# A change to a kernel

A Trainium2 kernel in raw Bass. Each change is traced through the code before it is run; then its result is given, and at the end why.

## The inputs

From the reference program:

~~~python
D_MODEL = 1024
BATCH = 1
SEQ = 512
DEPTH = 2
N_MIXERS = 2
SB_HEADS = 16
SB_HEAD_DIM = D_MODEL // SB_HEADS
Q_BLOCK = 128
HG_EXPAND = 128
HG_HEADS = D_MODEL // HG_EXPAND
HG_KEY_DIM = HG_EXPAND
HG_VAL_DIM = D_MODEL // HG_HEADS
HG_CHUNK = 64
D_FF = 4 * D_MODEL
N_SB = (DEPTH + N_MIXERS - 1) // N_MIXERS
N_HG = DEPTH // N_MIXERS
EPS = 1e-6
CHUNK = 64
CONV_K = 4
GLA_HEADS = 4
GLA_DK = 64
GLA_DV = 128
GLA_QK = GLA_HEADS * GLA_DK
GLA_WIDTH = GLA_HEADS * GLA_DV
GLA_GATE_RANK = 16
GLA_GATE_TEMP = 16.0
DIFF_HEADS = 4
DIFF_DH = 64
DIFF_DV = 2 * DIFF_DH
DIFF_QK = DIFF_HEADS * 2 * DIFF_DH
DIFF_WIDTH = DIFF_HEADS * DIFF_DV
MIX_WIDTH = GLA_WIDTH + DIFF_WIDTH
GLA_CONV_WIDTH = 2 * GLA_QK + GLA_WIDTH
SPLIT_SIZES = (GLA_QK, GLA_QK, GLA_WIDTH, GLA_GATE_RANK, GLA_WIDTH,
               DIFF_QK, DIFF_QK, DIFF_WIDTH, DIFF_WIDTH)
IN_WIDTH = 2 * GLA_QK + 2 * GLA_WIDTH + GLA_GATE_RANK + 2 * DIFF_QK + 2 * DIFF_WIDTH
_drawn_inputs = setup_inputs
def setup_inputs(seed=0):
    out = dict(first_inputs(seed))
    for name, value in second_inputs(seed + 1).items():
        if name != "x":
            out[name + "_2"] = value
    return out
def setup_inputs(seed=0):
    import zlib
    import numpy as np
    out = dict(_drawn_inputs(seed))
    spreads = {}
    factors = {'norm_gains': 2.988,
     'sb_q_gain': 8.0,
     'sb_k_gain': 8.0,
     'hg_norm_gain': 8.0,
     'b_ada_2': 3.701,
     'norm_g_2': 8.0,
     'w_gk_2': 3.286,
     'b_gk_2': 8.0,
     'gla_norm_g_2': 8.0,
     'qn_g_2': 8.0,
     'kn_g_2': 8.0,
     'lam_q1_2': 8.0,
     'lam_k1_2': 8.0,
     'lam_q2_2': 6.952,
     'lam_k2_2': 8.0,
     'diff_norm_g_2': 8.0}
    for name, (base, spread) in spreads.items():
        noise = np.random.default_rng([zlib.crc32(name.encode()), seed]).standard_normal(out[name].shape)
        drawn = base * np.exp(spread * noise) if base else spread * noise
        out[name] = __import__('jax').numpy.asarray(drawn.astype(out[name].dtype))
    for name, factor in factors.items():
        out[name] = (out[name] * factor).astype(out[name].dtype)
    return out
~~~

## The kernel

This version passes the check below. Parts that the changes do not touch are left out, as marked.

~~~python
import math
from contextlib import ExitStack
import numpy as np
import concourse.bass as bass
from concourse import mybir
P = 128
SEQ = 512
D_MODEL = 1024
KT = D_MODEL // P
ST = SEQ // P
D_FF = 4 * D_MODEL
FH = D_FF // 2 // P
EPS = 1e-6
LAM_INIT = [0.8 - 0.6 * math.exp(-0.3 * l) for l in range(2)]
NEG = -1e30
FAR = 1e30
DH = 64
PAIRS = D_MODEL // P
HG_HEADS = D_MODEL // P
CHUNK = 64
NCH = SEQ // CHUNK
DIFF_HEADS = 4
GLA_PAIRS = 2
GATE_RANK = 16
MOD_TILES = 3 * KT
F32 = mybir.dt.float32
F32R = mybir.dt.float32r
I32 = mybir.dt.int32
ALU = mybir.AluOpType
# ... lines 30 to 35 stand in the diff
T_HG = T_MLP0 + 2 * (FH + 2 * KT)
T_HG_O = T_HG + 4 * HG_HEADS
T_MLP1 = T_HG_O + KT
T_B2 = T_MLP1 + 2 * (FH + 2 * KT)
B2_TILES = 1 + 6 * GLA_PAIRS + 4 * DIFF_HEADS + KT
T_END = T_B2 + 2 * B2_TILES
RAW = 4
ADA = 3
UPDATES = 8 * KT
GLA_Q, GLA_K, GLA_V, GLA_R, GLA_Z, DIFF_Q, DIFF_K, DIFF_V, DIFF_Z = 0, 256, 512, 1024, 1040, 1552, 2064, 2576, 3088
B2_COLUMNS = [GLA_R]
for _p in range(GLA_PAIRS):
    B2_COLUMNS += [GLA_Q + P * _p, GLA_K + P * _p, GLA_V + 2 * P * _p, GLA_V + 2 * P * _p + P, GLA_Z + 2 * P * _p,
                   GLA_Z + 2 * P * _p + P]
for _h in range(DIFF_HEADS):
    B2_COLUMNS += [m + P * _h for m in (DIFF_Q, DIFF_K, DIFF_V, DIFF_Z)]
M_ONES, M_HEADS, M_ID, M_KEEP = range(4)
N_MATS = M_KEEP + ST
# ... lines 54 to 83 left out
def build_program(nc, stream, ada_w, x_in, vecs_in, mats_in, lvmask_in, wgk_in, y_out):
    with ExitStack() as ctx:
# ... lines 86 to 100 left out
        mats = sb("mats", [P, N_MATS, P], F32)
# ... lines 102 to 108 left out
        with nc.sbuf_tensor("a_hi1", [P, KT, SEQ], F32R) as a_hi1, nc.sbuf_tensor("a_lo1", [P, KT, SEQ], F32R) as a_lo1:
            pass
        scr2 = sb("scr2", [P, 16, SEQ], F32)
# ... lines 112 to 116 left out
        ps_zt = ctx.enter_context(nc.psum_tensor("ps_zt", [P, 4, SEQ], F32))
        ps_z, ps_t = [ps_zt[:, i] for i in range(3)], ps_zt[:, 3]
# ... lines 119 to 125 left out
        tile_used = sem("tile_used")
# ... lines 127 to 146 left out
        def vec(name, k=0):
            return vecs[:, VC[name] + k:VC[name] + k + 1]
# ... lines 149 to 158 left out
        def split_hi(act, t):
            act.wait_ge(raw_in[raw_slot(t)], raw_count(t))
            if t.rep >= 2:
                act.wait_ge(tile_used, t.of(1, -1))
# ... lines 163 to 171 left out
        def split_lo_dve(dve, t):
            dve.wait_ge(whi_ready, t.of(1, 1))
            dve.wait_ge(wlo_ready, t.v)
            nc.vector.tensor_tensor(w_lo[:, t.rep % 2], raw[:, raw_slot(t)], w_hi[:, t.rep % 2].bitcast(F32),
                                    ALU.subtract).then_inc(wlo_ready, 1)
        def gemm(pe, t, o, rhs, kts, first, last, waits=None, free=None):
# ... lines 178 to 193 left out
            if kts[-1][1] == KT - 1:
                ins.then_inc(tile_used, 1)
# ... lines 196 to 203 left out
        def early_hi(act, n, k, gain):
            act.activation(h_hi[:, k], x[:, k], ACT.Copy, scale=gain(k)).then_inc(hhi_ready, 1)
        def early_lo(dve, n, k, gain):
            dve.wait_ge(hhi_ready, KT * n + k + 1)
            nc.vector.scalar_tensor_tensor(h_lo[:, k], x[:, k], gain(k), h_hi[:, k].bitcast(F32), ALU.mult,
                                           ALU.subtract).then_inc(h_ready, 1)
        def rstd_act(act, n, power=-0.5):
            act.wait_ge(nstat_ready, n + 1)
            act.activation(rstd_x, ps_s[:], ACT.Ln, bias=small[:, 0:1], scale=1.0 / D_MODEL).then_inc(nln_done, 1)
            act.wait_ge(nln_done, n + 1)
            act.activation(rstd_x, rstd_x, ACT.Exp, scale=power).then_inc(nrstd_ready, 1)
# ... lines 215 to 220 left out
        def norm_pe(pe, n):
# ... lines 222 to 225 left out
            nc.tensor.matmul(ps_s[:], mats[:, M_ONES], acc[:], start=True, stop=True).then_inc(nstat_ready, 1)
        def norm_act(act, n, shift):
            rstd_act(act, n)
            for k in range(KT):
                act.wait_ge(h_tmp, KT * (n - 4) + k + 1)
                act.activation(h_hi[:, k], tmp_x[k % 2], ACT.Identity, bias=shift(k)).then_inc(hhi_ready, 1)
        def norm_dve(dve, n, gain, shift, tiles_before):
            dve.wait_ge(nrstd_ready, n + 1)
            nc.vector.memset(acc[:], 0.0).then_inc(acc_zero, 1)
            dve.wait_ge(tile_used, tiles_before)
            for k in range(KT):
# ... lines 237 to 239 left out
                nc.vector.scalar_tensor_tensor(tmp_x[k % 2], x[:, k], gain(k), rstd_x, ALU.mult,
                                               ALU.mult).then_inc(h_tmp, 1)
# ... lines 242 to 244 left out
        def lo_part(dve, n, k, shift):
            dve.wait_ge(hhi_ready, KT * n + k + 1)
            hi = h_hi[:, k].bitcast(F32)
            nc.vector.scalar_tensor_tensor(h_lo[:, k], tmp_x[k % 2], shift(k), hi, ALU.add,
                                           ALU.subtract).then_inc(h_ready, 1)
# ... lines 250 to 252 left out
        def resid_dve(dve, t, d, r, q, gate=None, squares=True, down=False, nxt=None):
            dve.wait_ge(tile_used, t.of(1, 1))
            xd, bank = x[:, d.v], ps_g[(d if down else t).rep % 2][:]
            if down:
                dve.wait_ge(x_ready, r.v)
                nc.vector.tensor_tensor(tmp_x[0], bank, rstd_x, ALU.mult).then_inc(scaled, 1)
# ... lines 259 to 262 left out
            else:
                nc.vector.scalar_tensor_tensor(xd, bank, gate(d), xd, ALU.mult, ALU.add).then_inc(x_ready, 1)
# ... lines 265 to 279 left out
        def prologue_act(act):
            c3 = small[:, 16:24]
            act.wait_ge(matr_ready, 3)
            act.activation(c3, c3, ACT.Exp, scale=-1.0).then_inc(csil_act, 1)
            act.wait_ge(csil_act, 1)
            act.activation(c3, c3, ACT.Ln, bias=1.0).then_inc(csil_act, 1)
            act.wait_ge(csil_dve, 1)
            act.activation(c3, small[:, 24:32], ACT.Exp).then_inc(csil_act, 1)
        def blocks(ap, n):
            return ap.rearrange("p (b n) -> p b n", n=n)
        class Unit:
# ... lines 291 to 294 left out
            def act_square(self, act, n, src):
                if n.rep:
                    act.wait_ge(self.stat_ready, n.v)
                act.activation(self.sq, src, ACT.Square).then_inc(self.sq_ready, 1)
# ... lines 299 to 304 left out
            def act_rstd(self, act, n, used, k):
# ... lines 306 to 308 left out
                act.activation(self.rstd, ps_s[:], ACT.Ln, bias=small[:, 0:1],
                               scale=1.0 / self.width).then_inc(self.ln_done, 1)
                act.wait_ge(self.ln_done, n.of(1, 1))
                act.activation(self.rstd, self.rstd, ACT.Exp, scale=-0.5).then_inc(self.rstd_ready, 1)
        class Turn:
            def __init__(self, name, bank):
                self.bank = bank
                self.src_ready, self.turned, self.done = (sem(name + "_src_ready"), sem(name + "_turned"),
                                                          sem(name + "_done"))
            def pe(self, pe, n, src, ready=None, free=None):
                pe.wait_ge(*(ready or (self.src_ready, n.of(1, 1))))
                if n.rep:
                    pe.wait_ge(self.done, n.v)
# ... lines 322 to 327 left out
            def dve(self, dve, n, dst):
                dve.wait_ge(self.turned, n.of(1, 1))
                nc.vector.tensor_copy(dst, self.bank[:]).then_inc(self.done, 1)
        class LogSig:
            def __init__(self, name, buf):
                self.buf = buf
                self.abs_ready, self.exp_done = sem(name + "_abs_ready"), sem(name + "_exp_done")
                self.ln_ready, self.ready = sem(name + "_ln_ready"), sem(name + "_ready")
            def dve_abs(self, dve, n, src):
                if n.rep:
                    dve.wait_ge(self.ready, n.v)
                absolute(self.buf, src).then_inc(self.abs_ready, 1)
            def act(self, act, n):
                act.wait_ge(self.abs_ready, n.of(1, 1))
                act.activation(self.buf, self.buf, ACT.Exp, scale=-1.0).then_inc(self.exp_done, 1)
                act.wait_ge(self.exp_done, n.of(1, 1))
                act.activation(self.buf, self.buf, ACT.Ln, bias=1.0).then_inc(self.ln_ready, 1)
            def dve_min(self, dve, n, src, dst):
                dve.wait_ge(self.ln_ready, n.of(1, 1))
                return nc.vector.scalar_tensor_tensor(dst, src, 0.0, self.buf, ALU.min,
                                                      ALU.subtract).then_inc(self.ready, 1)
# ... lines 349 to 358 left out
        qk_ready, z_ready, abs_ready, e_done, l_ready = (ev("qk_ready"), ev("z_ready"), ev("abs_ready"),
# ... lines 360 to 384 left out
        def att_pv(pe, b):
            pe.wait_ge(wt_second, b.of(ST, ST))
            pe.wait_ge(wt_first, b.of(ST, ST))
            pe.wait_ge(att_turn.done, b.of(1, 1))
# ... lines 389 to 432 left out
        def att_abs_act(act, a, j):
# ... lines 434 to 437 left out
            act.activation(e_b[j][:, :, 0:w], z_bank[Z_SIDE[j]][:, :, 0:w], ACT.Abs).then_inc(abs_ready, 1)
        def att_log_act(act, a, j):
            e = e_b[j][:, :, 0:P * (j + 1)]
            act.wait_ge(abs_ready, unit(a, j, 1))
# ... lines 442 to 569 left out
        def out_act(act, T, R, Q, squares=True, last=False, nxt=None):
# ... lines 571 to 576 left out
        def out_pool(pool, T, last=False):
            for d in range(KT - 2 if last else KT - 1):
                split_lo(pool, At(T + d + 2))
        def out_dve(dve, T, R, Q, gate=None, squares=True, nxt=None, low=False):
# ... lines 581 to 641 left out
        def ffn_act(act, m, T, n, R, Q, nxt=None):
# ... lines 643 to 645 left out
            for half in range(2):
                for quarter in (2 * half, 2 * half + 1):
                    dst = a_hi0 if quarter % 2 == 0 else a_hi1
                    for j in quarter_loop(act, m, quarter):
                        for k in range(4):
# ... lines 651 to 660 left out
                            act.wait_ge(tile_used, t.of(1, 1))
# ... lines 662 to 665 left out
                            act.activation(dst[:, At(k, j, 4).v], r_b[k % 2], ACT.Square).then_inc(ahi_ready, 1)
# ... lines 667 to 689 left out
        def ffn_dve(dve, m, T, n, R, Q, nxt=None):
# ... lines 691 to 693 left out
            for half in range(2):
                for quarter in (2 * half, 2 * half + 1):
                    hi, lo = (a_hi0, a_lo0) if quarter % 2 == 0 else (a_hi1, a_lo1)
                    for j in quarter_loop(dve, m, quarter):
                        for k in range(4):
# ... lines 699 to 704 left out
                            nc.vector.tensor_tensor(s_b[k % 2], r_b[k % 2], r_b[k % 2],
                                                    ALU.mult).then_inc(asq_ready, 1)
                            dve.wait_ge(asq_ready, u.of(1, 1))
                            dve.wait_ge(ahi_ready, u.of(1, 1))
                            nc.vector.tensor_tensor(lo[:, at], s_b[k % 2], hi[:, at].bitcast(F32),
                                                    ALU.subtract).then_inc(a_ready, 1)
# ... lines 711 to 719 left out
            nc.vector.scalar_tensor_tensor(mod[:, m, KT:2 * KT], mod[:, m, KT:2 * KT], 1.0, g, ALU.add,
                                           ALU.mult).then_inc(mod_ready, 1)
# ... lines 722 to 740 left out
        ORDER_HG = [NL - 1] + list(range(NL - 1))
# ... lines 742 to 783 left out
        def hg_pv_pe(pe, a):
            pe.wait_ge(hsel_done, a.of(8, 8))
            pe.wait_ge(hsi_ready, a.of(2, 2))
            pe.wait_ge(h_turn.done, a.of(1, 1))
# ... lines 788 to 829 left out
        def hg_e_act(act, a, l):
            if l == 7:
# ... lines 832 to 834 left out
                act.activation(kl_b[:, 0:SEQ - P], d_b[1][:, 0:SEQ - P], ACT.Exp, scale=-1.0).then_inc(hkp_ready, 1)
                act.activation(eb_b, bb[a.rep % 2], ACT.Exp).then_inc(heb_ready, 1)
# ... lines 837 to 841 left out
            act.activation(blocks(e2_b[l % 2], n), d[:, :, n:2 * n], ACT.Exp).then_inc(he_ready, 1)
            act.wait_ge(hdk_ready, exp_n(a, l))
            act.wait_ge(hlev_ready, a.of(NL, l if l >= 2 else 0))
            act.activation(blocks(kp_b[l % 2], 2 * n)[:, :, 0:n], d[:, :, 0:n], ACT.Exp,
                           scale=-1.0).then_inc(hkp_ready, 1)
        def hg_front_act(act, g, part):
            act.wait_ge(hu_ready, g.of(4, part + 1))
            if g.rep or part:
                act.wait_ge(h_ls.ready, g.of(3, max(part - 1, 0)))
            act.activation(ls_b, u_b[part % 2], ACT.Abs).then_inc(h_ls.abs_ready, 1)
            h_ls.act(act, g.map(3, max(part - 1, 0)))
        def hg_last_act(act, g, part):
            par = g.rep % 2
            if part == 0:
# ... lines 856 to 858 left out
                act.activation(kk[par], kf_b, ACT.Exp).then_inc(hk_ready, 1)
            else:
                dst, done = (qq[par], hqe_ready) if part == 2 else (sg[par], hsg_ready)
                act.wait_ge(h_ls.ready, g.of(3, part))
                act.activation(dst, dst, ACT.Exp).then_inc(done, 1)
        def hg_act(act, g, a, b):
# ... lines 865 to 893 left out
            if a:
                act.wait_ge(hinter_ready, a.of(2, 1))
                act.wait_ge(hpv_ready, a.v)
                act.activation(si_b[:, 0:SEQ], ps_z[2][:], ACT.Copy).then_inc(hsi_ready, 1)
                act.wait_ge(hinter_ready, a.of(2, 2))
                act.activation(si_b[:, SEQ:SEQ + 2 * P], ps_z[0][:, 0:2 * P], ACT.Copy).then_inc(hsi_ready, 1)
        def hg_front_dve(dve, g, part, stage=0):
# ... lines 901 to 903 left out
            if stage == 0:
                dve.wait_ge(tile_used, t.of(1, part + 1))
# ... lines 906 to 911 left out
                elif g.rep:
                    if part == 0:
                        dve.wait_ge(hq_ready, g.v)
                    else:
                        dve.wait_ge(h_ls.ready, g.of(3))
                nc.vector.tensor_tensor(bank, ps_g[part % 2][:], rstd_x, ALU.mult).then_inc(hu_ready, 1)
# ... lines 918 to 923 left out
            if part == 0:
# ... lines 925 to 928 left out
                dve.wait_ge(h_ls.ready, n.of(1, 1))
                nc.vector.tensor_tensor(kf_b, lf_b, bank, ALU.subtract).then_inc(hkf_ready, 1)
# ... lines 931 to 939 left out
                nc.vector.tensor_tensor(cc[par], bb[par], kf_b, ALU.subtract).then_inc(hc_ready, 1)
# ... lines 941 to 947 left out
        def hg_q_dve(dve, g):
            q = qq[g.rep % 2]
            dve.wait_ge(hqe_ready, g.of(1, 1))
            nc.vector.tensor_tensor(q, q, u_b[0], ALU.mult).then_inc(hq_ready, 1)
        def hg_qk_dve(dve, a, l):
            par = a.rep % 2
            if l == 7:
                dve.wait_ge(heb_ready, a.of(1, 1))
                dve.wait_ge(hinter_ready, a.of(2))
                nc.vector.tensor_tensor(qr_b[:, P:SEQ], qq[par][:, P:SEQ], eb_b[:, P:SEQ],
                                        ALU.mult).then_inc(hqr_ready, 1)
                dve.wait_ge(hkp_ready, exp_n(a, 7))
                nc.vector.tensor_scalar(kv_b[:, 0:P], kl_b[:, 0:P], eb_b[:, 2 * P - 1:2 * P], None,
                                        ALU.mult).then_inc(hqr_ready, 1)
                nc.vector.tensor_scalar(kv_b[:, P:2 * P], kl_b[:, P:2 * P], eb_b[:, 3 * P - 1:3 * P], None,
                                        ALU.mult).then_inc(hqr_ready, 1)
                dve.wait_ge(hqr_ready, a.of(4, 2))
                nc.vector.tensor_scalar(kv_b[:, 2 * P:3 * P], kv_b[:, 0:P], eb_b[:, 3 * P - 1:3 * P], None,
                                        ALU.mult).then_inc(hqr_ready, 1)
# ... lines 967 to 972 left out
            nc.vector.tensor_tensor(blocks(qp_b[l % 2], 2 * n)[:, :, n:2 * n], blocks(qq[par], 2 * n)[:, :, n:2 * n],
                                    blocks(e2_b[l % 2], n), ALU.mult).then_inc(hqk_ready, 1)
        def hg_sel_dve(dve, a, n):
# ... lines 976 to 981 left out
            dst, src, mask = blocks(sd_b, P), blocks(ps_z[n % 3][:], P), lvmask[:, ORDER_HG[n]]
            shape = [P, ST, P]
            if n:
                w = LEVELS[ORDER_HG[n]]
                dst, src = (v.rearrange("p i (b n) -> p i b n", n=2 * w)[:, :, :, w:2 * w] for v in (dst, src))
                mask, shape = blocks(mask, 2 * w)[:, :, w:2 * w], [P, ST, P // (2 * w), w]
            nc.vector.copy_predicated(dst, mask.unsqueeze(1).to_broadcast(shape), src).then_inc(hsel_done, 1)
        def hg_dve(dve, g, a, b):
# ... lines 990 to 1003 left out
            if b:
                dve.wait_ge(h_unit.rstd_ready, b.of(1, 1))
                dve.wait_ge(holo_ready, b.v)
                nc.vector.scalar_tensor_tensor(ot_b, ps_o[:], vec("hgg"), hrstd_b, ALU.mult,
                                               ALU.mult).then_inc(hot_ready, 1)
                dve.wait_ge(hot_ready, b.of(1, 1))
                dve.wait_ge(hsg_ready, b.of(1, 1))
                nc.vector.tensor_tensor(ot_b, ot_b, sg[b.rep % 2], ALU.mult).then_inc(hog_ready, 1)
# ... lines 1012 to 1014 left out
            if b:
                dve.wait_ge(hohi_ready, b.of(1, 1))
                nc.vector.tensor_tensor(a_lo0[:, b.v], ot_b, a_hi0[:, b.v].bitcast(F32),
                                        ALU.subtract).then_inc(holo_ready, 1)
# ... lines 1019 to 1038 left out
        def hg_d_pool(pool, a, l):
# ... lines 1040 to 1042 left out
            if l == 7:
                n = SEQ // P - 1
                nc.gpsimd.tensor_tensor(blocks(d[:, 0:n * P], P), blocks(c[:, 0:n * P], P),
                                        b[:, P - 1:n * P:P].unsqueeze(2).to_broadcast([P, n, P]),
                                        ALU.subtract).then_inc(hdk_ready, 1)
                return
            w = LEVELS[l]
            b, c, d = blocks(b, 2 * w), blocks(c, 2 * w), blocks(d, 2 * w)
            ref = b[:, :, w - 1:w].to_broadcast([P, SEQ // (2 * w), w])
            nc.gpsimd.tensor_tensor(d[:, :, w:2 * w], b[:, :, w:2 * w], ref, ALU.subtract).then_inc(hd_ready, 1)
            nc.gpsimd.tensor_tensor(d[:, :, 0:w], c[:, :, 0:w], ref, ALU.subtract).then_inc(hdk_ready, 1)
        def hg_pool(pool, g, a, b):
            for l in EXP_HG:
                if a: hg_d_pool(pool, a, l)
        ITEMS = [("gla", p) for p in range(GLA_PAIRS)] + [("diff", h) for h in range(DIFF_HEADS)]
        FIRST_TILE = {it: 1 + 6 * it[1] if it[0] == "gla" else 1 + 6 * GLA_PAIRS + 4 * it[1] for it in ITEMS}
        OWN = {"gla": {}, "diff": {1: [("evac", 0)], 2: [("stat", "q")], 3: [("evac", 1)], 4: [("stat", "k")],
# ... lines 1060 to 1079 stand in the diff
                                  10: [("olo", 1)]},
                ("diff", "diff"): {0: [("scores", 0)], 1: [("scores", 1)], 2: [("attn", 0), ("scores", 2)],
                                   4: [("attn", 1), ("scores", 3)], 5: [("attn", 2)], 7: [("attn", 3)],
                                   8: [("pv",), ("square", "o")], 9: [("stat", "o")], 10: [("olo", "o")]}}
        LAST, D2, D3 = ITEMS[-1], ITEMS[-2], ITEMS[-1]
        DRAIN = [step for group in (
            (("out", 0, 0, 2),), (("pv", D2), ("square", "o", D2)), (("scores", 1, D3),), (("soft", 0, D3),),
            (("out", 0, 2, 4),), (("attn", 0, D3),), (("ln", 3, D3), ("stat", "o", D2), ("scores", 2, D3)),
            (("evac2", 3, D3), ("exp", 3, D3), ("soft", 1, D3)), (("out", 0, 4, 6),),
            (("attn", 1, D3), ("evac3", 3, D3), ("scores", 3, D3)), (("olo", "o", D2), ("soft", 2, D3)),
            (("out", 1, 0, 3),), (("attn", 2, D3), ("soft", 3, D3)), (("out", 1, 3, 6),), (("attn", 3, D3),),
            (("out", 0, 6, 7),), (("pv", D3), ("square", "o", D3)), (("out", 1, 6, 7),),
            (("stat", "o", D3), ("olo", "o", D3))
        ) for step in group]
        def schedule():
            steps = [("gemm", 0, 0), ("gemm", 0, 1), ("gate_in",)]
            left = {}
            before = None
            for it in ITEMS + [None]:
                n = 0 if it is None else (12 if it[0] == "gla" else 8)
                due = [list(left.get(i, [])) for i in range(16)]
# ... lines 1101 to 1109 stand in the diff
                        for s in back[i]:
                            due[i].append(s + (before,))
                            if s[0] == "scores":
                                due[i].append(("soft", s[1], before))
                if it == LAST:
                    due[6].append(("scores", 0, it))
                for half in range(n):
                    steps.append(("gemm", FIRST_TILE[it] + half // 2, half % 2))
                    steps += due[half]
                left = {i - n: due[i] for i in range(n, 16) if due[i]}
                if it is None:
                    steps += [("split",)] + DRAIN
                before = it
            return steps
# ... lines 1124 to 1130 stand in the diff
        def swish_n(c, it, l):
            return l * len(SWISH) + SWISH.index((c, it)) + 1
        def item_n(it, l, per=1):
            return (l * (GLA_PAIRS if it[0] == "gla" else DIFF_HEADS) + it[1]) * per
        def parity(it):
            return ITEMS.index(it) % 2
# ... lines 1137 to 1142 stand in the diff
        at_b = scr2[:, 6:10]
        def s_bank(it, j, m):
            return ps_zt[:, 2 * (j % 2) + m] if it == LAST else ps_z[m]
        def t_bank(it, j):
            return ps_zt[:, 2 * (j % 2)] if it == LAST else ps_z[2]
        p_b = [[scr2[:, 10 + 2 * j + m] for m in range(2)] for j in range(2)]
        b_ls, b_turn = LogSig("b_ls", bls_b), Turn("b_turn", ps_t)
        b_unit = Unit("b_unit", M_HEADS, DH, bsq_b, brstd_b)
        cv_first = ev("cv_first")
        bstd_used, bexp_ready, bres_ready, cv_done, dv_ready = (ev("bstd_used"), ev("bexp_ready"), ev("bres_ready"),
                                                                ev("cv_done"), ev("dv_ready"))
        glr_ready, gate_ready, gx_ready, gb_ready = ev("glr_ready"), ev("gate_ready"), ev("gx_ready"), ev("gb_ready")
        gdec_ready, gdec_exp, gdec_end, gk_ready = ev("gdec_ready"), ev("gdec_exp"), ev("gdec_end"), ev("gk_ready")
# ... lines 1156 to 1162 left out
        N_BACK = 2 * GLA_PAIRS + DIFF_HEADS
        def out_n(it, m, l):
            return l * N_BACK + (2 * it[1] + m if it[0] == "gla" else 2 * GLA_PAIRS + it[1])
# ... lines 1166 to 1186 left out
        def silu_src(c, it, l):
            return cv_b[c % 2] if it[0] == "gla" and c < 4 else ps_g[(T_B2 + l * B2_TILES + FIRST_TILE[it] + c) % 2][:]
        def b2_pe(pe, l):
            T = T_B2 + l * B2_TILES
            for s in STEPS:
# ... lines 1192 to 1208 left out
                elif s[0] == "stat":
                    n = nth(STATS, s[1:], l)
# ... lines 1211 to 1213 left out
                    nc.tensor.matmul(ps_s[:], mats[:, stat_src(s[1], it, l)[1]], bsq_b, start=True,
                                     stop=True).then_inc(b_unit.stat_ready, 1)
                elif s[0] == "turn":
                    src = {"k": res[parity(it)][1], 0: res[parity(it)][2], 1: res[parity(it)][3], "v": bvT_b}[s[1]]
                    n = nth(TURNS, s[1:], l)
                    if s[1] == "k":
                        pe.wait_ge(gk_ready, item_n(it, l) + 1)
                    elif s[1] in (0, 1):
                        pe.wait_ge(bres_ready, swish_n(2 + s[1], it, l))
                    else:
                        pe.wait_ge(dv_ready, item_n(it, l) + 1)
                    if n.v:
                        pe.wait_ge(b_turn.done, n.v)
                    for i in range(ST):
                        ts = slice(P * i, P * i + P)
                        ins = nc.tensor.transpose(ps_t[:, ts], src[:, ts], mats[:, M_ID])
                    ins.then_inc(b_turn.turned, 1)
                elif s[0] == "update":
                    pe.wait_ge(b_turn.done, nth(TURNS, ("k", it), l).v + 1)
                    for c in range(NCH):
                        r = slice(CHUNK * (c % 2), CHUNK * (c % 2) + CHUNK)
                        for m in range(2):
                            ins = nc.tensor.matmul(
                                ps_z[c % 2][DH * m:DH * m + DH, P * (c // 2):P * (c // 2) + P],
                                ktok_b[r, P * (c // 2) + DH * m:P * (c // 2) + DH * m + DH],
                                vtok_b[m][r, P * (c // 2):P * (c // 2) + P], start=True, stop=True,
                                skip_group_check=True)
                    ins.then_inc(gu_ready, 1)
                elif s[0] == "read":
                    n = item_n(it, l)
                    pe.wait_ge(gs_ready, (n + 1) * NCH)
                    pe.wait_ge(bog_ready, out_n(it, 0, l))
                    pe.wait_ge(bres_ready, swish_n(0, it, l))
                    for c in range(NCH):
                        cs = slice(CHUNK * c, CHUNK * c + CHUNK)
                        for m in range(2):
                            r = slice(DH * m, DH * m + DH)
                            ins = nc.tensor.matmul((ps_o if m == 0 else ps_z[2])[:, cs], st_b[r, P * c:P * c + P],
                                                   res[parity(it)][0][r, cs], start=True, stop=True)
                            if c == NCH - 1:
                                ins.then_inc(go_ready, 1)
                elif s[0] == "scores":
                    j, w = s[1], P * (s[1] + 1)
                    pe.wait_ge(bstd_used, nth(STATS, ("k", it), l).v + 1)
# ... lines 1258 to 1260 left out
                    elif j == 1:
                        pe.wait_ge(dat_ready, n)
                        pe.wait_ge(b_turn.done, nth(TURNS, ("v", it), l).v + 1)
                    else:
                        pe.wait_ge(dat_ready, n + j - 1)
                    for m in range(2):
                        r = slice(DH * m, DH * m + DH)
                        nc.tensor.matmul(s_bank(it, j, m)[:, 0:w], res[parity(it)][0][r, P * j:P * j + P],
                                         res[parity(it)][1][r, 0:w], start=True, stop=True).then_inc(ds_ready, 1)
                elif s[0] == "attn":
# ... lines 1271 to 1274 left out
                    for i in range(j + 1):
                        ts = slice(P * i, P * i + P)
                        ins = nc.tensor.transpose(t_bank(it, j)[:, ts], p_b[j % 2][0][:, ts], mats[:, M_ID])
                    ins.then_inc(dturned, 1)
                elif s[0] == "pv":
                    pe.wait_ge(dat_ready, (item_n(it, l) + 1) * ST)
                    pe.wait_ge(bog_ready, out_n(it, 0, l))
                    for i in range(ST):
                        ins = nc.tensor.matmul(ps_o[:, P * i:SEQ], res[parity(it)][2][:, P * i:P * i + P],
                                               at_b[:, i, P * i:SEQ], start=(i == 0), stop=(i == ST - 1))
                    ins.then_inc(dpv_ready, 1)
        def b2_act(act, l):
            T = T_B2 + l * B2_TILES
            for s in STEPS:
                it = s[-1]
                if s[0] == "gemm" and s[2] == 0 and s[1]:
                    split_hi(act, At(T + s[1] + 1))
                elif s[0] == "gate_in":
                    act.wait_ge(tile_used, T + 1)
                    act.activation(glr_b[0:GATE_RANK], ps_g[T % 2][0:GATE_RANK], ACT.Copy).then_inc(glr_ready, 1)
                elif s[0] == "split":
                    split_hi(act, At(T + B2_TILES - KT + 1))
# ... lines 1297 to 1305 stand in the diff
                    if swish_n(c, it, l) > 2:
                        act.wait_ge(bres_ready, swish_n(c, it, l) - 2)
                    act.activation(cv_b[c % 2], ps_g[(T + FIRST_TILE[it] + c) % 2][:], ACT.Copy,
                                   scale=vec(f"conv{l}", 3 * KT + conv_tile(c, it))).then_inc(cv_first, 1)
                elif s[0] == "ln":
                    b_ls.act(act, nth(SILUS, s[1:], l))
                elif s[0] == "exp":
                    act.wait_ge(b_ls.ready, nth(SILUS, s[1:], l).v + 1)
                    dst = res[parity(it)][s[1]]
                    act.activation(dst, dst, ACT.Exp).then_inc(bexp_ready, 1)
                elif s[0] == "evac" and it[0] == "diff" and s[1] < 3:
                    tile = FIRST_TILE[it] + s[1]
                    act.wait_ge(tile_used, T + tile + 1)
                    bank = ps_g[(T + tile) % 2][:]
                    if s[1] < 2:
                        b_unit.act_square(act, nth(STATS, ("qk"[s[1]], it), l), bank)
                    else:
                        n = nth(TURNS, ("v", it), l)
                        if n.v:
                            act.wait_ge(b_turn.turned, n.v)
                        act.activation(bvT_b, bank, ACT.Copy).then_inc(dv_ready, 1)
                elif s[0] == "square":
                    n = nth(STATS, s[1:], l)
                    src, mat, width = stat_src(s[1], it, l)
                    if s[1] in (0, 1):
                        act.wait_ge(go_ready, item_n(it, l, 2) + s[1] + 1)
                        b_unit.act_square(act, n, src[:])
                    elif s[1] == "o":
                        act.wait_ge(dpv_ready, item_n(it, l) + 1)
# ... lines 1335 to 1343 left out
                elif s[0] == "decay":
                    act.wait_ge(gdec_ready, item_n(it, l) + 1)
                    act.activation(dec_b, dec_b, ACT.Exp, scale=-1.0 / 16).then_inc(gdec_exp, 1)
                    act.wait_ge(gs_ready, item_n(it, l) * NCH)
                    act.activation(sml[:, 0:NCH], gb_b[it[1]][:, CHUNK - 1:SEQ:CHUNK], ACT.Exp,
                                   scale=1.0 / 16).then_inc(gdec_end, 1)
                elif s[0] == "scores":
                    j, w = s[1], P * (s[1] + 1)
                    for m in range(2):
                        n = (item_n(it, l) * ST + j) * 2 + m
                        act.wait_ge(dneg_ready, n + 1)
                        if n >= 4:
                            act.wait_ge(dattn_ready, (n - 2) // 2)
                            act.wait_ge(dturned, (n - 2) // 2)
                        k = 2 * j + m
                        act.activation(p_b[j % 2][m][:, 0:w], s_bank(it, j, m)[:, 0:w], ACT.Exp, bias=sml[:, 24 + k:25 + k],
                                       accum_out=sml[:, 32 + k:33 + k]).then_inc(dexp_ready, 1)
                elif s[0] == "attn" and it == LAST:
                    j, n = s[1], item_n(it, l) * ST + s[1]
                    act.wait_ge(dturned, n + 1)
                    act.wait_ge(dpv_ready, item_n(it, l))
                    act.activation(at_b[:, 0:j + 1, P * j:P * j + P], blocks(t_bank(it, j)[:, 0:P * (j + 1)], P),
                                   ACT.Copy).then_inc(dat_ready, 1)
# ... lines 1367 to 1389 stand in the diff
                    src = silu_src(c, it, l)
                    dve.wait_ge(cv_first, (l * GLA_PAIRS + it[1]) * 4 + c + 1)
                    done = (l * GLA_PAIRS + it[1]) * 12 + 3 * c
                    for tap in range(1, 4):
                        if tap > 1:
                            dve.wait_ge(cv_done, done + tap - 1)
# ... lines 1396 to 1406 stand in the diff
                elif s[0] == "evac3":
                    b2_silu_dve(dve, l, s[1], it, silu_src(s[1], it, l))
                elif s[0] == "stat":
                    n = nth(STATS, s[1:], l).v
                    src = stat_src(s[1], it, l)[0]
                    dve.wait_ge(b_unit.rstd_ready, n + 1)
                    if s[1] in ("q", "k"):
                        gain = vec(f"qn{l}") if s[1] == "q" else small[:, 3 + l:4 + l]
                        nc.vector.scalar_tensor_tensor(res[parity(it)]["qk".index(s[1])], src[:], gain, brstd_b,
                                                       ALU.mult, ALU.mult).then_inc(bstd_used, 1)
                        continue
                    m = s[1] if it[0] == "gla" else 0
                    k = out_n(it, m, l)
                    gain = vec(f"gla_g{l}") if it[0] == "gla" else small[:, 5 + l:6 + l]
                    dve.wait_ge(bolo_ready, k)
                    nc.vector.scalar_tensor_tensor(bot_b, src[:], gain, brstd_b, ALU.mult,
                                                   ALU.mult).then_inc(bstd_used, 1)
                    dve.wait_ge(bstd_used, n + 1)
                    z = res[parity(it)][4 + m] if it[0] == "gla" else res[parity(it)][3]
                    nc.vector.tensor_tensor(bot_b, bot_b, z, ALU.mult).then_inc(bog_ready, 1)
                elif s[0] == "olo":
                    k = out_n(it, s[1] if it[0] == "gla" else 0, l)
                    dve.wait_ge(bohi_ready, k + 1)
                    nc.vector.tensor_tensor(a_lo0[:, k % N_BACK], bot_b, a_hi0[:, k % N_BACK].bitcast(F32),
                                            ALU.subtract).then_inc(bolo_ready, 1)
                elif s[0] == "turn":
                    dst = {"k": ktok_b, 0: vtok_b[0], 1: vtok_b[1], "v": res[parity(it)][2]}[s[1]]
                    b_turn.dve(dve, nth(TURNS, s[1:], l), dst)
                elif s[0] == "decay2":
# ... lines 1436 to 1442 stand in the diff
                    dve.wait_ge(gdec_end, n + 1)
                    dve.wait_ge(go_ready, 2 * n)
                    for c in range(NCH):
                        u = ps_z[c % 2][:, P * (c // 2):P * (c // 2) + P]
                        if c == 0:
                            nc.vector.tensor_copy(st_b[:, 0:P], u).then_inc(gs_ready, 1)
                        else:
                            dve.wait_ge(gs_ready, n * NCH + c)
                            nc.vector.scalar_tensor_tensor(st_b[:, P * c:P * c + P], st_b[:, P * (c - 1):P * c],
                                                           sml[:, c:c + 1], u, ALU.mult, ALU.add).then_inc(gs_ready, 1)
                elif s[0] == "scores":
                    j, w = s[1], P * (s[1] + 1)
                    for m in range(2):
                        n = (item_n(it, l) * ST + j) * 2 + m
# ... lines 1457 to 1459 left out
                        nc.vector.memset(z[0:CHUNK, w - CHUNK:w], NEG).then_inc(dmask_ready, 1)
# ... lines 1461 to 1463 left out
                        nc.vector.tensor_scalar(sml[:, 24 + k:25 + k], sml[:, 16 + k:17 + k], -1.0, None,
                                                ALU.mult).then_inc(dneg_ready, 1)
                elif s[0] == "soft":
# ... lines 1467 to 1472 left out
                    nc.vector.tensor_scalar(p0, p0, r0, None, ALU.mult).then_inc(dp_ready, 1)
# ... lines 1474 to 1476 left out
                    nc.vector.tensor_scalar(r1, r1, sml[:, 48 + l:49 + l], None, ALU.mult).then_inc(dscale_ready, 1)
                    dve.wait_ge(dp_ready, n + 1)
                    dve.wait_ge(dscale_ready, n + 1)
                    nc.vector.scalar_tensor_tensor(p0, p1, r1, p0, ALU.mult, ALU.add).then_inc(dattn_ready, 1)
                elif s[0] == "attn" and it != LAST:
                    j, n = s[1], item_n(it, l) * ST + s[1]
                    dve.wait_ge(dturned, n + 1)
                    dve.wait_ge(dpv_ready, item_n(it, l))
# ... lines 1485 to 1487 left out
        def b2_pool(pool, l):
            T = T_B2 + l * B2_TILES
            for s in STEPS:
# ... lines 1491 to 1494 left out
                elif s[0] == "decay":
                    it = s[-1]
                    pool.wait_ge(gb_ready, (l * 2 + it[1] + 1) * NCH)
                    pool.wait_ge(gk_ready, item_n(it, l))
                    g = blocks(gb_b[it[1]], CHUNK)
                    nc.gpsimd.tensor_tensor(blocks(dec_b, CHUNK), g,
                                            g[:, :, CHUNK - 1:CHUNK].to_broadcast([P, NCH, CHUNK]),
                                            ALU.subtract).then_inc(gdec_ready, 1)
# ... lines 1503 to 1506 left out
        def _(sp):
# ... lines 1508 to 1513 left out
            sp.dma_start(mats[:], mats_in.rearrange("p (m f) -> p m f", f=P)).then_inc(mats_in_sem, 16)
# ... lines 1515 to 1572 left out
        def _(dve):
# ... lines 1574 to 1576 left out
            nc.vector.tensor_scalar(small[:, 1:2], vec("kg"), float(DH) ** -0.5, None, ALU.mult).then_inc(matr_ready, 1)
            c = vecs[:, VC["c"]:VC["c"] + KT]
            absolute(small[:, 16:24], c).then_inc(matr_ready, 1)
            for l in range(2):
# ... lines 1581 to 1584 left out
                nc.vector.tensor_tensor(sml[:, 52 + 2 * l:54 + 2 * l], q, k, ALU.mult).then_inc(matr_ready, 1)
            dve.wait_ge(csil_act, 2)
            nc.vector.scalar_tensor_tensor(small[:, 24:32], c, 0.0, small[:, 16:24], ALU.min,
                                           ALU.subtract).then_inc(csil_dve, 1)
# ... lines 1589 to 1595 left out
            nc.vector.tensor_tensor(csil, c, small[:, 16:24], ALU.mult).then_inc(csil_dve, 1)
            dve.wait_ge(csil_act, 4)
            for l in range(2):
# ... lines 1599 to 1601 left out
                nc.vector.tensor_tensor(sml[:, 48 + l:49 + l], sml[:, 57 + 2 * l:58 + 2 * l], sml[:, 60:61],
                                        ALU.subtract).then_inc(lam_ready, 1)
# ... lines 1604 to 1609 left out
            nc.vector.memset(scr2[:, 4:9], 0.0).then_inc(hzero, 1)
# ... lines 1611 to 1631 left out
def lay_out(np, a):
# ... lines 1633 to 1670 left out
    mats = np.stack([r == r + 0 * c, r // DH == c // DH, r == c] + keep,
# ... lines 1672 to 1693 left out
~~~

## The check

Each version is built for the chip and then run in the instruction-level simulator with its race detector on. The run must end, and the outputs must be finite and agree with the reference within bounds. A version can fail by a data race, a semaphore race, a deadlock, NaN or inf, wrong values, a read of memory that it has not written, or a refusal by the build. The simulator fills memory that was never written with NaN and refuses most reads of bytes that still belong to an earlier tile. The race detector takes semaphore waits and drains, with what follows from them, as order. Queue order serves between TensorE's matmuls and transposes, except in the row-tile case below; on another engine it does not order a compute instruction's write after an earlier compute instruction's read, whatever the distance. It also counts as data races, when nothing orders them, two engines on one PSUM bank and 32-partition quadrant, reads included; two matmuls from different row tiles of one tiling mode into one bank and quadrant; and two Pool instructions in which different Q7 cores both read or both write the same 16 partitions, the cores being counted from each operand's start partition. A wait on an engine's compute instruction covers its earlier compute instructions. Most reads of SBUF or PSUM bytes last written under another tensor's name are refused, padding included.

## Change 1, to the kernel above

~~~diff
--- before.py
+++ after.py
@@ -30,6 +30,7 @@
 ACT = mybir.ActivationFunctionType
 AX = mybir.AxisListType
 EXP_LN = "natural_log_exp_and_others"
+SILU = "silu_and_others"
 T_ATT = 0
 T_ATT_O = T_ATT + 3 * PAIRS
 T_MLP0 = T_ATT_O + KT
@@ -1060,20 +1061,13 @@
                                    5: [("evac", 2)], 6: [("turn", "v")], 7: [("evac", 3)],
                                    8: [("ln", 3), ("evac2", 3), ("exp", 3)], 9: [("evac3", 3)]}}
         for _c in range(4):
-            OWN["gla"].setdefault(2 * _c + 1, []).extend([("taps", _c), ("evac", _c)])
-            OWN["gla"].setdefault(2 * _c + 2, []).append(("ln", _c))
-            OWN["gla"].setdefault(2 * _c + 3, []).append(("evac2", _c))
-            OWN["gla"][2 * _c + 4] = [("exp", _c), ("evac3", _c)]
-        for _i in (1, 3, 5, 7, 9):
-            OWN["gla"][_i].sort(key=lambda s: ("taps", "evac2", "evac").index(s[0]))
+            OWN["gla"].setdefault(2 * _c + 1, []).append(("taps", _c))
+            OWN["gla"][2 * _c + 3] = [("silu", _c)]
         for _c in range(4, 6):
-            OWN["gla"].setdefault(2 * _c + 1, []).append(("evac", _c))
-            OWN["gla"].setdefault(2 * _c + 2, []).extend([("ln", _c), ("evac2", _c), ("exp", _c)])
-            OWN["gla"].setdefault(2 * _c + (3 if _c == 4 else 2), []).insert(0 if _c == 4 else 3, ("evac3", _c))
-        BACK = {("gla", "gla"): {0: [("decay",)], 1: [("decay2",)], 2: [("turn", 0)], 4: [("turn", 1)],
-                                 6: [("turn", "k")], 8: [("update",)], 10: [("read",), ("square", 0)],
-                                 11: [("stat", 0), ("square", 1)], 12: [("olo", 0)], 13: [("stat", 1)],
-                                 14: [("olo", 1)]},
+            OWN["gla"].setdefault(2 * _c + 1, []).append(("silu", _c))
+        BACK = {("gla", "gla"): {0: [("turn", 0)], 1: [("turn", "k")], 2: [("turn", 1)], 4: [("update",)],
+                                 6: [("read",)], 8: [("square", 0)], 12: [("stat", 0), ("square", 1)],
+                                 13: [("olo", 0), ("stat", 1)], 14: [("olo", 1)]},
                 ("gla", "diff"): {0: [("decay",)], 1: [("decay2",), ("turn", 0)], 2: [("turn", 1)],
                                   3: [("turn", "k")], 4: [("update",)], 6: [("read",), ("square", 0)],
                                   7: [("stat", 0), ("square", 1)], 8: [("olo", 0)], 9: [("stat", 1)],
@@ -1101,9 +1095,14 @@
                 if it:
                     for i in OWN[it[0]]:
                         due[i] += [s + (it,) for s in OWN[it[0]][i]]
-                    if it[0] == "gla":
-                        due[0].append(("gate", it[1]))
-                        due[1].insert(0, ("gate2", it[1]))
+                    if it == ITEMS[0]:
+                        due[0] += [("gate", p) for p in range(GLA_PAIRS)]
+                        due[1].insert(0, ("gate2", 0))
+                        due[2] += [("gate2", 1), ("decay", it)]
+                        due[3].insert(0, ("functions", SILU))
+                        due[6].append(("decay2", it))
+                    elif it == ITEMS[GLA_PAIRS]:
+                        due[0].insert(0, ("functions", EXP_LN))
                 if before and it:
                     back = BACK[before[0], it[0]]
                     for i in back:
@@ -1124,7 +1123,7 @@
         STEPS = schedule()
         STATS = [s[1:] for s in STEPS if s[0] == "stat"]
         TURNS = [s[1:] for s in STEPS if s[0] == "turn"]
-        SWISH = [s[1:] for s in STEPS if s[0] == "evac3"]
+        SWISH = [s[1:] for s in STEPS if s[0] in ("silu", "evac3")]
         SILUS = [s if s[0] == "gate" else s[1:] for s in STEPS if s[0] == "gate" or s[1:] in SWISH and s[0] == "evac"]
         def nth(order, key, l):
             return At(l * len(order) + order.index(key))
@@ -1137,6 +1136,7 @@
         res = [[scr[:, 6 * i + k] for k in range(6)] for i in range(2)]
         cv_b, bls_b, gx_b, glr_b = [scr[:, 12], scr[:, 13]], scr[:, 14], scr[:, 15], scr[:, 16]
         gb_b = [scr2[:, 0], scr2[:, 1]]
+        gx_b, gls_b = [gx_b, scr2[:, 14]], [bls_b, scr2[:, 15]]
         bsq_b, brstd_b, bot_b, bvT_b = (scr2[:, 2 + i] for i in range(4))
         dec_b, ktok_b, vtok_b = scr2[:, 6], scr2[:, 7], [scr2[:, 8], scr2[:, 9]]
         st_b = scr2[:, 10:12].rearrange("p a s -> p (a s)")
@@ -1297,9 +1297,25 @@
                 elif s[0] == "gate":
                     p = s[1]
                     act.wait_ge(gate_ready, l * 2 + p + 1)
-                    act.wait_ge(gb_ready, (l * 2 + p) * NCH)
-                    act.activation(gx_b, ps_z[p][:], ACT.Identity, bias=vec(f"b_gk{l}", p)).then_inc(gx_ready, 1)
-                    b_ls.act(act, nth(SILUS, s, l))
+                    n = nth(SILUS, s, l).v
+                    act.wait_ge(gb_ready, l * 2 * NCH)
+                    act.activation(gx_b[p], ps_z[p][:], ACT.Identity, bias=vec(f"b_gk{l}", p)).then_inc(gx_ready, 1)
+                    act.wait_ge(gx_ready, l * 2 + p + 1)
+                    act.wait_ge(b_ls.ready, n - p)
+                    act.activation(gls_b[p], gx_b[p], ACT.Abs).then_inc(b_ls.abs_ready, 1)
+                    act.wait_ge(b_ls.abs_ready, n + 1)
+                    act.activation(gls_b[p], gls_b[p], ACT.Exp, scale=-1.0).then_inc(b_ls.exp_done, 1)
+                    act.wait_ge(b_ls.exp_done, n + 1)
+                    act.activation(gls_b[p], gls_b[p], ACT.Ln, bias=1.0).then_inc(b_ls.ln_ready, 1)
+                elif s[0] == "functions":
+                    act.preload_act_table_set(s[1])
+                elif s[0] == "silu":
+                    c = s[1]
+                    if c < 4:
+                        act.wait_ge(cv_done, (l * GLA_PAIRS + it[1]) * 12 + 3 * c + 3)
+                    else:
+                        act.wait_ge(tile_used, T + FIRST_TILE[it] + c + 1)
+                    act.activation(res[parity(it)][c], silu_src(c, it, l), ACT.Silu).then_inc(bres_ready, 1)
                 elif s[0] == "taps":
                     c = s[1]
                     act.wait_ge(tile_used, T + FIRST_TILE[it] + c + 1)
@@ -1367,23 +1383,20 @@
         def b2_silu_dve(dve, l, c, it, src):
             dve.wait_ge(bexp_ready, swish_n(c, it, l))
             dst = res[parity(it)][c]
-            scale = float(DH) ** -0.5 if it[0] == "gla" and c == 0 else 1.0
-            nc.vector.scalar_tensor_tensor(dst, dst, scale, src, ALU.mult, ALU.mult).then_inc(bres_ready, 1)
+            nc.vector.tensor_tensor(dst, dst, src, ALU.mult).then_inc(bres_ready, 1)
         def b2_dve(dve, l):
             T = T_B2 + l * B2_TILES
             for s in STEPS:
                 it = s[-1]
-                if s[0] == "gate":
-                    p, n = s[1], nth(SILUS, s, l)
-                    dve.wait_ge(gx_ready, l * 2 + p + 1)
-                    b_ls.dve_abs(dve, n, gx_b)
-                elif s[0] == "gate2":
+                if s[0] == "gate2":
                     p, n = s[1], nth(SILUS, ("gate", s[1]), l)
-                    b_ls.dve_min(dve, n, gx_b, gx_b)
+                    dve.wait_ge(b_ls.ln_ready, n.v + 1)
+                    nc.vector.scalar_tensor_tensor(gx_b[p], gx_b[p], 0.0, gls_b[p], ALU.min,
+                                                   ALU.subtract).then_inc(b_ls.ready, 1)
                     dve.wait_ge(b_ls.ready, n.v + 1)
                     for c in range(NCH):
                         cs = slice(CHUNK * c, CHUNK * c + CHUNK)
-                        nc.vector.tensor_tensor_scan(gb_b[p][:, cs], mats[:, M_ONES, 0:CHUNK], gx_b[:, cs], 0.0,
+                        nc.vector.tensor_tensor_scan(gb_b[p][:, cs], mats[:, M_ONES, 0:CHUNK], gx_b[p][:, cs], 0.0,
                                                      ALU.mult, ALU.add).then_inc(gb_ready, 1)
                 elif s[0] == "taps":
                     c, bank = s[1], ps_g[(T + FIRST_TILE[it] + s[1]) % 2]
@@ -1396,11 +1409,9 @@
                         nc.vector.scalar_tensor_tensor(src[:, tap:SEQ], bank[:, 0:SEQ - tap],
                                                        vec(f"conv{l}", (3 - tap) * KT + conv_tile(c, it)),
                                                        src[:, tap:SEQ], ALU.mult, ALU.add).then_inc(cv_done, 1)
-                elif s[0] == "evac" and (it[0] == "gla" or s[1] == 3):
+                elif s[0] == "evac" and s[1] == 3:
                     c = s[1]
                     dve.wait_ge(tile_used, T + FIRST_TILE[it] + c + 1)
-                    if it[0] == "gla" and c < 4:
-                        dve.wait_ge(cv_done, (l * GLA_PAIRS + it[1]) * 12 + 3 * c + 3)
                     b_ls.dve_abs(dve, nth(SILUS, (c, it), l), silu_src(c, it, l))
                 elif s[0] == "evac2":
                     b_ls.dve_min(dve, nth(SILUS, s[1:], l), silu_src(s[1], it, l), res[parity(it)][s[1]])
@@ -1436,7 +1447,8 @@
                     dve.wait_ge(gdec_exp, item_n(it, l) + 1)
                     dve.wait_ge(bres_ready, swish_n(1, it, l))
                     k = res[parity(it)][1]
-                    nc.vector.tensor_tensor(k, k, dec_b, ALU.mult).then_inc(gk_ready, 1)
+                    nc.vector.scalar_tensor_tensor(k, k, float(DH) ** -0.5, dec_b, ALU.mult,
+                                                   ALU.mult).then_inc(gk_ready, 1)
                 elif s[0] == "update":
                     n = item_n(it, l)
                     dve.wait_ge(gu_ready, n + 1)
~~~

### Trace

1. The hunks in order.
 - Constant `SILU`, a table set name.
 - `OWN["gla"]` now holds `taps` and `silu` only; `evac`, `ln`, `evac2`, `exp`, `evac3` go for gla. `BACK[("gla","gla")]` loses `decay`/`decay2` and moves the rest.
 - `schedule()`: both `gate` steps sit in slot 0 of gla 0, `gate2` 1 and `decay` in slot 2, `decay2` in slot 6; `functions` steps are added.
 - `SWISH` now counts `silu` and `evac3`.
 - `gx_b`, `gls_b` become pairs, with `scr2[:, 14]` and `scr2[:, 15]` as second halves.
 - ACT: new `gate` body, `functions`, `silu` (incrementing `bres_ready`).
 - DVE: `b2_silu_dve` without scale; no DVE `gate`; `gate2` on pairs; `evac` only for index 3; `decay2` takes the `DH ** -0.5` factor.

2. gla slots run by hand. c=0 gives slot 1 `taps 0` and slot 3 `silu 0`; c=1 appends `taps 1` to slot 3 and sets slot 5 to `silu 1`. The end is slot 7 `silu 2, taps 3`, slot 9 `silu 3, silu 4`, slot 11 `silu 5`. Each gemm for tile c ends at half 2c+1, so `taps c` follows its gemm. The list is complete: six `silu` per gla item.

3. Counts after the change. `SWISH` per layer holds 6 + 6 `silu` entries for the two gla items and one `evac3` for each of four diff heads, 16 in all. `SILUS` holds two gates and four `(3, diff)` entries, 6 per layer, because gla no longer has `evac`.

4. Is `b_ls` consistent with the new gate? For l=0, gate 0 has n=0: it waits `b_ls.ready` 0, then `abs_ready` 1, `exp_done` 1. Gate 1 has n=1: it waits `ready` at n-p = 0, then 2 and 2. `gate2` waits `ln_ready` 1 and 2. The diff entry n=2 waits `ready` 2 in `dve_abs`. For l=1, gate 0 has n=6 and waits `ready` 6, so the DVE increments of `abs_ready` from the diff heads are already in. These counts agree.

5. Is `gx_b[p]` safe? `gx_b[1]` is written by the Identity activation, read by Abs after `act.wait_ge(gx_ready, l * 2 + p + 1)`, and rewritten by DVE after `ln_ready`, which covers that Abs. The printed names in this phase use `scr2` up to 13 (`p_b` reaches 10 + 3), so 14 and 15 clash with none of them. Who used them in earlier phases lies in left-out lines.

6. PSUM: ACT reads `ps_z[1]` in gate 1, and gla 0's `update` writes `ps_z[1]`. `update` waits on the k turn, which waits `gk_ready`, which follows `dve.wait_ge(gdec_exp, item_n(it, l) + 1)`. The `decay` Exp comes later on ACT than gate 1, and a wait on an instruction covers its earlier ones. The PE gate's own waits are left out.

7. z is now written by ACT, `silu` 4 and 5. Does the DVE product with `z` wait for ACT? `dve.wait_ge(b_unit.rstd_ready, n + 1)` waits on an ACT Exp issued after both `silu` steps of that item, so z is covered. The read of q on PE has `bres_ready` at `swish_n(0, it, l)`, and the v turns have `swish_n(2 + s[1], it, l)`; both numbers fit the new order.

8. The factor: k gets 0.125 in `decay2`, q no longer gets it. The state is linear in k and the read is linear in q, so the product is unchanged. For diff the old scale was 1.0, so dropping it changes nothing.

9. Tables: `functions` with SILU stands at gla 0's slot 3, after `decay` with its Exps in slot 2. EXP_LN is inserted first in diff 0's slot 0, ahead of the leftover `stat 0` from gla,gla slot 12. No printed Exp or Ln step falls between. The Trainium skill lists Silu as an activation function; it does not name a set `silu_and_others`, so the name cannot be confirmed.

10. The removed `exp` steps. Which increment went with them? In ACT, `act.activation(dst, dst, ACT.Exp).then_inc(bexp_ready, 1)` runs only for `exp` steps. Before the change there were 16 `exp` steps per layer, 12 for gla and 4 for diff, matching 16 `SWISH` entries. Now gla has none; its `silu` increments `bres_ready` only. So `bexp_ready` rises by 4 per layer.

11. Who waits on it? `b2_silu_dve` keeps the context line `dve.wait_ge(bexp_ready, swish_n(c, it, l))`. `swish_n` is unchanged in form: `l * len(SWISH) + SWISH.index((c, it)) + 1`. For the first diff head at l=0, the entry `(3, ("diff", 0))` follows twelve gla entries, so its index is 12 and the wait is for 13.

12. What value can it have there? `("exp", 3)` of diff 0 has run at most once: 1. Even with every diff head's `exp` in layer 0 done, it would be 4; both layers give 8. No value reaches 13. Could a left-out line add the missing increments? The old counts matched one for one (16 exps against indices 1 to 16), and the added lines contain no `bexp_ready`. So the wait cannot be met.

13. Where it bites: `evac3` at slot 9 of diff 0 is carried over (n=8) to slot 1 of diff 1. DVE stops there. The product into `res[0][3]` is never made, later DVE steps such as diff 0's remaining `soft` work never issue, and the kernel never ends. The queue holds no way past it.

14. Other places, briefly. `taps` waits `bres_ready` at `swish_n - 2`: for gla 1, c=0 this is 5, satisfied by `silu 4` of gla 0. `act_square` order against `STATS` at the gla to diff seam is stat 0, square 1, stat 1, then evac 0, which agrees.

15. Weighing: the accesses traced up to diff 1's slot 1 close on printed waits, while the unknown table name and the unseen PE gate waits stay only possible. The certain fault on every schedule is DVE waiting for `bexp_ready` 13 with at most 4 increments coming in that layer. The forecast is a hang in the first layer of this block.

Verdict before the run: it deadlocks (chance of passing: 3 in 100).

### Result

The version failed with a data race.

~~~text
RaceCondition: Single-core race (core 0)
READ(scr2) without proper synchronization with prior op WRITE(scr2) which is DVE instruction #1071, but this READ is only synchronized with DVE instructions through #1070.
Prior Instruction I-14335 : DVE TensorCopy wait:S[b_turn_turned]>=3 out=[dt.float32@scr2_set+4608:[[8192, 128], [1, 512]]] in=[dt.float32@ps_zt_set+1536:[[2048, 128], [1, 512]]]  update:S[b_turn_done]++1
Current Instruction I-5167 :  PE Matmult out=[dt.float32@ps_zt_set+131072:[[2048, 64], [1, 128]]] in=[dt.float32@scr2_set+4608:[[8192, 64], [1, 128]], dt.float32@scr2_set+3648:[[8192, 64], [1, 64]]] start_tensor_calc=True stop_tensor_calc=True tile_size=(64, 64) tile_position=(0, 64) 
~~~

## Trying a fix

The PE matmul reads `scr2` at 4608 = 9 * 512, `vtok_b[1]`, and at 3648, inside `ktok_b`: it belongs to `update`. The DVE copy that waits `b_turn_turned` 3 writes `vtok_b[1]`. Change 1's `BACK[("gla", "gla")]` puts the turns in the order 0, "k", 1, but `update` still waits `b_turn.done` at the place of "k", which is 2; the old order had "k" last. The repair has to wait for the latest of the three turns. Doing so in `update` keeps the new schedule and serves both orders. The same kind of slip stands in `b2_silu_dve`: as steps 10 to 13 find, `bexp_ready` no longer counts gla items, yet the wait still uses `swish_n`. It needs `item_n(it, l) + 1`.

~~~diff
--- before.py
+++ after.py
@@ -1230,5 +1230,5 @@
                     ins.then_inc(b_turn.turned, 1)
                 elif s[0] == "update":
-                    pe.wait_ge(b_turn.done, nth(TURNS, ("k", it), l).v + 1)
+                    pe.wait_ge(b_turn.done, max(nth(TURNS, (m, it), l).v for m in ("k", 0, 1)) + 1)
                     for c in range(NCH):
                         r = slice(CHUNK * (c % 2), CHUNK * (c % 2) + CHUNK)
@@ -1382,5 +1382,5 @@
                                    ACT.Copy).then_inc(dat_ready, 1)
         def b2_silu_dve(dve, l, c, it, src):
-            dve.wait_ge(bexp_ready, swish_n(c, it, l))
+            dve.wait_ge(bexp_ready, item_n(it, l) + 1)
             dst = res[parity(it)][c]
             nc.vector.tensor_tensor(dst, dst, src, ALU.mult).then_inc(bres_ready, 1)
~~~

For gla 0 in layer 0 `update` now waits for 3, the copy named in the message; turn 1 stands in slot 2, ahead of `update` in slot 4, so no cycle arises. Diff heads wait `bexp_ready` at 1 to 4 and 5 to 8, exactly what their `exp` steps give. The left-out gemm waits on banks now read by ACT, and the accuracy of the Silu table, remain the risk, a moderate one. Chance of passing: 72 in 100.

The patched version passed the check.

The run confirms that the patched version passes in the simulator; it was not run on a chip. The patch cures the race and keeps change 1 whole. It gives up one overlap: the m = 0 matmuls, which read `vtok_b[0]`, now wait for the third copy too. The two hunks were run only together, so the `bexp_ready` hunk rests on the count of 4 `exp` steps per layer, not on a hang seen.

## Why change 1 failed

A cross-engine read needs a wait that covers the write it reads, directly or through what follows from it; this is the check's rule on semaphore waits. One wait on a shared count covers several copies only if it reaches the last of them. In the passing kernel turn "k" came last (slots 2, 4, 6), so its count covered all three.

The chip is exposed too: the Trainium skill's architecture page says engines run in parallel, ordered only by semaphores, so stale `vtok_b[1]` is possible, though not certain (not run).

The trace in hindsight. Step 6 used "`update` waits on the k turn" to clear the PSUM bank, and never asked which turn was now last. Step 7 checked the inputs of the v turns by `swish_n(2 + s[1], it, l)` but not their outputs, `vtok_b`. Step 1 reduced the reorder to "moves the rest". Listing turn 0, "k", 1 beside the unchanged wait would have exposed the shortfall. Step 15's claim that "the accesses traced up to diff 1's slot 1 close on printed waits" therefore gives no assurance for `update`: step 6 traced its PSUM writes but not its reads of `vtok_b`.

Steps 10 to 13 do hold as arithmetic, so by the printed lines that hang is a second fault (no run showed it). It lies at diff 1's slot 1, later than `update` in gla 1's slot 4, so forecasting it as the first failure was the error. The patched version mends that wait as well.

To carry over. When steps sharing one counting semaphore are reordered, list the new order and check that each consumer's waits, with what follows from them, reach the last producer of every buffer it reads, not only the one that used to be last.
